# A change to a kernel

A Trainium2 kernel in raw Bass. Each change is traced through the code before it is run; then its result is given, and at the end why.

## The inputs

From the reference program:

~~~python
D_MODEL = 1024
BATCH = 1
SEQ = 512
DEPTH = 2
GRID_W = 64
CTX_LEN = 256
Q_BLOCK = 128
EPS = 1e-6
ROPE_BASE = 10000.0
H_A = 8
Q_LORA = 384
KV_LORA = 256
NOPE_A = 64
ROPE_A = 32
V_A = 64
H_B = 4
DH_B = 64
V_B = 2 * DH_B
D_FF = 2816
CONV_W = 3
QKV_B = H_B * 2 * DH_B
IN_W = Q_LORA + KV_LORA + ROPE_A + 3 * QKV_B + 2 * D_MODEL
N_EVEN = (DEPTH + 1) // 2
N_ODD = DEPTH // 2
POOL_WINDOWS = (2, 4, 8, 16)
POOL_GROUPS = 4
POOL_WIDTH = D_MODEL // 2
POOL_GDIM = POOL_WIDTH // POOL_GROUPS
SGU_GROUPS = 4
SGU_WIDTH = D_MODEL // 2
SGU_GDIM = SGU_WIDTH // SGU_GROUPS
SGU_CHUNK = 128
EVEN_IN = POOL_WIDTH + 2 * SGU_WIDTH
EVEN_MIX = POOL_WIDTH + SGU_WIDTH
NSA_HEADS = 8
NSA_KV_GROUPS = 2
NSA_HPG = NSA_HEADS // NSA_KV_GROUPS
NSA_HEAD_DIM = 64
NSA_WIDTH = NSA_HEADS * NSA_HEAD_DIM
NSA_KV_WIDTH = NSA_KV_GROUPS * NSA_HEAD_DIM
CMP_BLOCK = 32
CMP_STRIDE = 16
CMP_HIDDEN = 128
SEL_BLOCK = 64
SEL_TOPK = 16
WINDOW = 512
FORCE_SCORE = 1.0e4
ROPE_THETA = 500000.0
def setup_inputs(seed=0):
    out = dict(first_inputs(seed))
    for name, value in second_inputs(seed + 1).items():
        if name != "x":
            out[name + "_2"] = value
    return out
def setup_inputs(seed=0):
    import zlib
    import numpy as np
    out = dict(_drawn_inputs(seed))
    spreads = {}
    factors = {'g_mix': 8.0,
     'g_ffn': 3.745,
     'g_q': 8.0,
     'g_kv': 8.0,
     'lam_q1': 7.201,
     'lam_k1': 8.0,
     'lam_q2': 6.692,
     'lam_k2': 7.873,
     'g_sub': 8.0,
     'conv_b': 8.0,
     'ev_sgu_ln_b_2': 6.504,
     'od_cmp_k_pos_2': 8.0}
    for name, (base, spread) in spreads.items():
        noise = np.random.default_rng([zlib.crc32(name.encode()), seed]).standard_normal(out[name].shape)
        drawn = base * np.exp(spread * noise) if base else spread * noise
        out[name] = __import__('jax').numpy.asarray(drawn.astype(out[name].dtype))
    for name, factor in factors.items():
        out[name] = (out[name] * factor).astype(out[name].dtype)
    return out
~~~

## The kernel

This version passes the check below. Parts that the changes do not touch are left out, as marked.

~~~python
import itertools
import math
from contextlib import ExitStack
import numpy as np
from concourse import mybir
P = 128
D = 1024
DC = D // P
N_LAT, N_CTX = 512, 256
N_TOK = N_LAT + N_CTX
CTX, LAT = (0, N_CTX), (N_CTX, N_TOK)
DEPTH = 2
# ... lines 13 to 24 left out
Z_GB = Z_GA + D
# ... lines 26 to 56 left out
def blocks_of(name):
    def step(start, end, width):
        return [[(a, min(a + width, end))] for a in range(start, end, width)]
    if name == "w_ada":
        return step(0, 6 * D, 256)
    if name == "w_in":
# ... lines 63 to 66 left out
        return blocks + [[(Z_GA + a, Z_GA + a + P), (Z_GB + a, Z_GB + a + P)] for a in range(0, D, P)]
# ... lines 68 to 73 left out
    if name == "w_br":
        return [[(a, a + P), (D + a, D + a + P)] for a in range(0, D, P)]
    if name in ("w_up", "ffn_up"):
        return [[(a, a + P), (F + a, F + a + P)] for a in range(0, F, P)]
    if name in ("w_down", "ffn_down"):
        return step(0, D, P)
    if name in ("w_out", "ev_w_out", "od_w_out"):
        return step(0, D, 256)
# ... lines 82 to 90 left out
ROWS = {"w_ada": D, "w_in": D, "w_uq": Q_LORA, "w_ukv": KV_LORA, "w_br": 512, "w_out": D, "w_up": D,
        "w_down": F // 2, "ffn_up": D, "ffn_down": F // 2, "ev_w_in": D, "ev_w_out": D, "od_w_in": D, "od_w_out": D,
        "cmp_w1": CMP_BLOCK * NSA_D}
LAYERS = {n: 1 if n[:3] in ("ev_", "od_") else DEPTH for n in ROWS}
LAYERS["w_down"] = LAYERS["ffn_down"] = 2 * DEPTH
def block_table(name):
    nk, at, out = ROWS[name] // P, 0, []
    for _ in range(LAYERS[name]):
# ... lines 99 to 103 left out
VEC1 = [("g_mix", DC), ("g_ffn", DC), ("g_q", Q_LORA // P), ("g_kv", KV_LORA // P), ("g_sub", 1),
# ... lines 105 to 108 left out
    at, out = 0, {}
# ... lines 110 to 121 left out
class Signal:
    def __init__(self, sem, name, book, step):
        self.sem, self.name, self.step, self.count, self.at = sem, name, step, 0, {}
        self.known = book["counts"].get(name) if book else None
# ... lines 126 to 128 left out
        self.at[key] = self.count
        return self.sem, self.step
class Queue:
    def __init__(self):
        self.e, self.passed = None, {}
    def wait_ge(self, signal, *key):
        if signal.known is None:
            return
        self.wait_count(signal.sem, signal.name, signal.known[key] * signal.step)
    def wait_count(self, sem, name, n):
        if self.passed.get(name, 0) < n:
            self.passed[name] = n
            self.e.wait_ge(sem, n)
class Buffers:
    def __init__(self, name, views, book, signals):
        self.name, self.views, self.signals = name, views, signals
        self.n, self.where, self.held, self.given = 0, {}, [None] * len(views), {}
        self.known = book["places"].get(name) if book else None
        self.given_back = book["given"].get(name) if book else None
# ... lines 148 to 170 left out
class Layout:
    def __init__(self, arena, start, end):
        self.arena, self.at, self.end = arena, start, end
    def __call__(self, *shape, words=None):
        n = int(np.prod(shape))
        a = self.at
        self.at += n
        assert self.at <= self.end, (self.at, self.end)
        v = words(a, n) if words else self.arena[:, a:a + n]
        if len(shape) == 2:
            return v.rearrange("p (a b) -> p a b", a=shape[0])
        if len(shape) == 3:
            return v.rearrange("p (a b c) -> p a b c", a=shape[0], b=shape[1])
        return v
EARLY = (1, 3, 5, 7)
def early_gates(streams):
    return [(m, s, g) for m in EARLY for s, g in itertools.product(streams, range(2))]
GATE_AT = {2: ((3, 4, 6, 7), (10, 11, 13, 14), (17, 18, 19, 20), (21, 23, 24, 26)),
           1: ((3, 5), (7, 9), (11, 13), (15, 17))}
def split_order():
    out = []
    for l in range(DEPTH):
        out += [("w_in", l, b) for b in range(4)]
        out += [("w_uq", l, 0), ("w_ukv", l, 0), ("w_uq", l, 1)]
        out += [("w_in", l, b) for b in range(4, 6)]
        out.append(("w_in", l, 6))
        for h in range(1, H_B):
            out += [("w_in", l, 6 + h), ("w_in", l, 6 + H_B + EARLY[h - 1])]
        out.append(("w_in", l, 6 + H_B + EARLY[-1]))
        for m in range(DC):
            out += [("w_in", l, 6 + H_B + m)] * (m not in EARLY) + [("w_br", l, m)]
        out += [("w_out", l, b) for b in range(DC // 2)]
        for half in range(2):
            out += [("w_up", l, half * HALF_FC + m) for m in range(HALF_FC)]
            out += [("w_down", 2 * l + half, m) for m in range(DC)]
    for l in range(DEPTH):
        pre = ("ev", "od")[l]
        out += [(pre + "_w_in", 0, b) for b in range(len(blocks_of(pre + "_w_in")))]
        out += [(pre + "_w_out", 0, b) for b in range(DC // 2)]
        for half in range(2):
            out += [("ffn_up", l, half * HALF_FC + m) for m in range(HALF_FC)]
            out += [("ffn_down", 2 * l + half, m) for m in range(DC)]
    return out
HEADS = [("A", h) for h in range(H_A)] + [("B", h) for h in range(H_B)]
def pairs_of(streams):
    out = []
    for n, (kind, h) in enumerate(HEADS):
        for s in streams:
            for q0 in range(s[0], s[1], 2 * P):
                keys = N_TOK if s == LAT else N_CTX
# ... lines 221 to 233 stand in the diff
    slots = [(p["i"], c) for p in pairs for c in range(p["chunks"])]
    first = {i: x for x, (i, c) in enumerate(slots) if c == 0}
    per_head = len(pairs) // len(HEADS)
    def pieces(n):
        kind, h = HEADS[n]
        if kind == "A":
            steps = [[("a_q", n, h, s)] for s in streams] + [[("a_k", n, h, s)] for s in (LAT, CTX)]
            if h == 3:
                steps[len(streams) - 1].append(("prepare",))
            if h == H_A - 1:
                steps[-1] += [("prepare",), ("prepare",)]
            return steps
        steps = []
        if h == 0:
            for b in range(2):
                steps += [[("v_b", b, t)] for t in range(N_TOK // P)]
                steps[-1].append(("prepare",))
        steps += [[("b_qk", n, h, 0, s)] for s in streams] + [[("b_rope", n, h, 0)]]
        steps += [[("b_qk", n, h, 1, s)] for s in (LAT, CTX)] + [[("b_rope", n, h, 1)]]
        steps[-2].append(("prepare",))
        return steps
    plan = [dict(scores=[], pieces=[]) for _ in slots]
    start, at = [], 0
    for p in pairs:
        for a in range(2):
            t = 2 * p["i"] + a
            if p["i"] == 0:
                start.append(("scores", t))
                continue
            at = max(at, first[p["i"]] - 3 + a)
            plan[at]["scores"].append(("scores", t))
    scored = {t: x for x, slot in enumerate(plan) for _, t in slot["scores"]}
    for n in range(1, len(HEADS)):
        steps = pieces(n)
        lo = scored.get(2 * per_head * (n - 1) - 1, -1) + 1 if n > 1 else 0
        hi = scored[2 * per_head * n]
        for i, step in enumerate(steps):
            plan[lo + i * (hi - lo) // len(steps)]["pieces"].append(step)
    gates = [[] for _ in slots]
    second_kind = first[H_A * per_head]
    for x, of_chunk in zip(GATE_AT[len(streams)], EARLY):
        for y, key in zip(x, [(m, s, g) for m, s, g in early_gates(streams) if m == of_chunk]):
# ... lines 276 to 292 left out
    def of_norm(x, what):
        out.extend((what, y) for at, y in ob.get(what, ()) if at == x)
    for x, (i, c) in enumerate(slots):
# ... lines 296 to 316 left out
    for x, y in enumerate(values, len(slots)):
        of_values(x, *y)
        of_norm(x, "ob_square")
    for what in ("ob_sum", "ob_root", "ob_norm"):
        of_norm(len(slots) + len(values), what)
    return out
def build(nc, dram, out, book):
    with ExitStack() as ctx:
# ... lines 325 to 329 left out
        with nc.sbuf_tensor("split_inputs", [P, 2 * DC * N_TOK], F32R) as hs:
            pass
        hs_words = ctx.enter_context(nc.sbuf_tensor("inputs", [P, 2 * DC * N_TOK], F32))
        half_n = arena_n // 2
        with nc.sbuf_tensor("split_low", [P, half_n], F32R) as low, nc.sbuf_tensor("split_high", [P, half_n], F32R) as high:
            pass
        with nc.sbuf_tensor("before_hidden", [P, hid_at], F32), \
                nc.sbuf_tensor("split_hidden", [P, 2 * HALF_FC * N_TOK], F32R) as hid:
            pass
        def split_words(a, n):
            assert a + n <= half_n or a >= half_n, (a, n)
            return low[:, a:a + n] if a < half_n else high[:, a - half_n:a - half_n + n]
        arena = ctx.enter_context(nc.sbuf_tensor("arena", [P, arena_n], F32))
# ... lines 343 to 362 left out
        squared = signal("squared")
# ... lines 364 to 384 left out
        dotted = signal("ada_dotted")
        modded = signal("modded")
        added = signal("added")
        conv = signal("conv")
# ... lines 389 to 398 left out
        c_in, ident_in, wide_in, vec_in, lam_in, const_in = (
            load(n) for n in ("c", "ident", "wide", "vec", "lam", "const"))
# ... lines 401 to 411 left out
        common = Layout(arena, 0, arena_n)
# ... lines 413 to 418 left out
        wide = common(2, D)
        common_rows = common.at
        row_all = common(2 * T2)
        rstd_all = common(2 * T2)
        rstd = rstd_all.rearrange("p (a b) -> p a b", a=2)
        vec2 = common(DEPTH, NV2)
        vecx = common(NV2X)
        vec = common(DEPTH, NV1)
        common_end = common.at
        rows = buffers("row", [row_all[:, i * T2:(i + 1) * T2] for i in range(2)])
        lay = Layout(arena, common_end, arena_n)
# ... lines 430 to 435 left out
        lam_s = lay(DEPTH, 5)
        gsub_s = lay(DEPTH)
# ... lines 438 to 465 left out
        def raw_slot(key):
            return book["slots"][key] if book else 0
# ... lines 468 to 567 left out
        scratch = Layout(arena, region, arena_n)
        first_w = [scratch(SLOT) for _ in range(8)]
        junk = scratch(D)
        lam_q, lam_k, lam_p = scratch(2, 2, 64), scratch(2, 2, 64), scratch(2, 2, 64)
        mod_rows = [arena[:, region + i * T2:region + (i + 1) * T2] for i in range(2)]
        ffn_rows_at = hid_at + 2 * HALF_FC * N_TOK
        lam_inits = [0.8 - 0.6 * math.exp(-0.3 * l) for l in range(DEPTH)]
        STREAMS = (LAT, CTX)
        def tokens_of(l):
            return slice(LAT[0] if l == DEPTH - 1 else 0, N_TOK)
        def mine(l):
            return STREAMS[:1] if l == DEPTH - 1 else STREAMS
        def sp_setup():
            sp.e.dma_start(silu_c, dram["c_pair"].rearrange("(c p) t -> p c t", p=P)).then_inc(*c_in())
            sp.e.dma_start(ident, dram["ident"]).then_inc(*ident_in())
            for b in range(8):
# ... lines 584 to 586 left out
                if b == 0:
                    sp.e.dma_start(wide, dram["c_wide"]).then_inc(*wide_in())
# ... lines 589 to 618 left out
        def act_setup():
# ... lines 620 to 622 left out
            act.e.activation(wide, wide, ACT.Silu).then_inc(*activated("wide"))
# ... lines 624 to 633 left out
            act.wait_ge(dotted, "lam")
            act.e.activation(lam_s[:, :, 2:4], lam_s[:, :, 0:2], ACT.Exp).then_inc(*exped("lam"))
            act_prepare()
        def dve_setup():
            for _ in range(N_SLOTS):
                errand("raw")
            dve.wait_ge(activated, "wide")
            errand("store_wide")
            before = None
            for b in range(8):
# ... lines 644 to 646 left out
                for j in range(2):
                    for s in range(2):
                        if before:
                            dve.wait_ge(dotted, *before)
                        before = ("first", b, j, s)
                        dve.e.tensor_tensor_reduce(
                            junk, first_w[b][:, j * D:(j + 1) * D], wide[:, s, :], 1.0, 0.0, ALU.mult, ALU.add,
                            mods[0][:, 2 * b + j, s:s + 1]).then_inc(*dotted(*before))
# ... lines 655 to 657 left out
            dve.e.tensor_reduce(lam_s[:, :, 0:2], lam_p, AX.X, ALU.add).then_inc(*dotted("lam"))
            dve.wait_ge(exped, "lam")
            for l in range(DEPTH):
# ... lines 661 to 664 left out
            for l in range(DEPTH):
# ... lines 666 to 670 left out
            dve.wait_ge(dotted, *before)
            dve_prepare()
        def dve_mods(l, groups, streams):
            for g in groups:
                for s in range(streams):
                    v = mods[l][:, g * DC:(g + 1) * DC, s]
                    a = C1["b_ada"][0] + g * DC
                    dve.e.tensor_tensor(v, v, vec[:, l, a:a + DC], ALU.add).then_inc(*modded("bias", l, g, s))
        def dve_gain(l, which, g, gname, streams):
            a = C1[gname][0]
            for s in range(streams):
                dve.wait_ge(modded, "bias", l, g, s)
                dve.e.scalar_tensor_tensor(
                    out=gain[:, which, :, s], in0=mods[l][:, g * DC:(g + 1) * DC, s], scalar=1.0,
                    in1=vec[:, l, a:a + DC], op0=ALU.add, op1=ALU.mult).then_inc(*modded("gain", l, which, s))
        mod_y = {which: buffers(f"mod_{which}", v) for which, v in
                 ((0, mod_rows), (1, [arena[:, ffn_rows_at + i * T2:ffn_rows_at + (i + 1) * T2] for i in range(2)]))}
# ... lines 688 to 715 left out
        head_lay = Layout(arena, half_n0, arena_n)
# ... lines 717 to 719 left out
        wide_rows = Layout(arena, head_lay.at, arena_n)
        PR = head_lay(3, N_TOK)
        PT = [head_lay(2, 4 * P, words=split_words) for _ in range(2)]
        spare = Layout(arena, wide_at, wide_at + 2 * D)
        PT.append(spare(2, 4 * P, words=split_words))
        ROWS6 = [PR[:, j, :] for j in range(3)] + [row_all[:, 0:N_TOK], rstd_all[:, 0:N_TOK], spare(N_TOK)]
# ... lines 726 to 729 left out
        low_lay = Layout(arena, region, half_n0)
        OS_A = low_lay(2, 2 * P)
        QT = low_lay(T2)
        KRF = arena[:, region:region + N_TOK]
        VB = Layout(arena, half_n0, arena_n)(6, H_B, 2 * P, words=split_words)
        P2 = Layout(arena, half_n0 + 6 * H_B * 2 * P, half_n0 + (CQ.shape[2] + 2) * 2 * N_TOK)(2, N_TOK)
        VA = Layout(arena, common_end, common_end + DC * N_TOK)(6, H_A, P, words=split_words)
        x_lay = Layout(arena, common_end, common_end + DC * N_TOK)
# ... lines 738 to 1239 left out
                elif what == "turn":
                    i, c = at
                    if c == 0:
                        if pairs[i]["kind"] == "A":
                            for t in (2 * i, 2 * i + 1):
                                st = stats[:, t % n_stat, :]
                                dve.wait_ge(exped, l, t, 0)
                                dve.e.reciprocal(st[:, 4:5], st[:, 2:3]).then_inc(*stat("inverse", l, t))
                    hi, lo = (PT[dve_chunks[i, c] % 3][:, j, :] for j in range(2))
                    dve.wait_ge(w_half, "turn", l, i, c)
                    dve.e.tensor_tensor(lo, banks.at("turn", l, i, c), hi.bitcast(F32), ALU.subtract).then_inc(
                        *banks.back(("turn", l, i, c), taken, "turn", l, i, c))
                elif what == "values":
                    i, c = at
                    p = pairs[i]
                    if c < p["chunks"] - 1:
                        continue
                    dve.wait_ge(copied, "o", l, i)
                    if p["kind"] == "A":
                        dst = OS_A[0:V_A, i % 2, :]
                        dve.e.tensor_tensor(dst, o[0:V_A, :], dst, ALU.add).then_inc(*halves_sum("o", l, i))
                        dve.wait_ge(halves_sum, "o", l, i)
                        dve.e.tensor_tensor(dst, dst, inv[0:V_A, :], ALU.mult).then_inc(
                            *banks.back(("o", l, i), scaled, "o", l, i))
                        errand("store_o", l, i)
                    else:
                        dst = OS_B[:, p["n"] % 2, pair_cols(p)]
                        dve.e.tensor_tensor(dst, dst, inv, ALU.mult).then_inc(*banks.back(("o", l, i), scaled, "o", l, i))
                elif what == "gate_out":
                    errand("store_gate", l, *at)
                elif what == "ob_norm":
                    n, = at
                    dst = OS_B[:, n % 2, tokens_of(l)]
                    dve.wait_ge(rooted, "ob", l, n)
                    dve.e.scalar_tensor_tensor(out=dst, in0=dst, scalar=gsub_s[:, l:l + 1], in1=SQ_B[:, n % 2, tokens_of(l)],
                                               op0=ALU.mult, op1=ALU.mult).then_inc(*normed("ob", l, n))
                    errand("store_ob", l, n)
            errand("load_wide", l)
        dots = []
        def ada_load(slots, part):
            n = sum(1 for _ in part["loads"])
# ... lines 1281 to 1287 stand in the diff
                if n == len(part["halves"]):
                    return
                al, b, j, streams = part["halves"][n]
                part["done"].append(n)
                dve.wait_ge(wide_back, dve_layer[0])
                dve.wait_ge(ada_in[slots[n % len(slots)]], al, b, j)
                for s in range(streams):
                    if dots:
                        dve.wait_ge(dotted, *dots[-1])
                    dots.append((al, b, j, s))
                    dve.e.tensor_tensor_reduce(rstd_all, ADA[slots[n % len(slots)]], wide[:, s, :], 1.0, 0.0, ALU.mult,
                                               ALU.add, mods[al][:, 2 * b + j, s:s + 1]).then_inc(*dotted(*dots[-1]))
                ada_load(slots, part)
        dve_layer = [0]
        merge_lay = Layout(arena, half_n0, arena_n)
        OH = merge_lay(2, 8, N_TOK, words=split_words)
        PG = merge_lay(4, N_TOK)
        OT = [merge_lay(N_TOK) for _ in range(3)]
# ... lines 1306 to 1312 stand in the diff
            pairs = pairs_of(mine(l))
            for i in (len(pairs) - 2, len(pairs) - 1):
                pe.wait_ge(scaled, "o", l, i)
            for s in mine(l):
                pe.wait_ge(logged, "ob", l, len(HEADS) - 1, s)
            for m in range(DC):
                if m not in EARLY:
                    w = pe_block("w_in", l, 6 + H_B + m)
                    for s in mine(l):
                        for g in range(2):
                            pe_gate(l, m, s, g, w, turn6.next())
                w = pe_block("w_br", l, m)
                for s in mine(l):
                    n = s[1] - s[0]
                    for g in range(2):
                        ps = banks.take(pe, "branch", l, m, s, g, place=turn6.next())
                        o = [(OH[:, 0, 4 * g + k, s[0]:s[1]], OH[:, 1, 4 * g + k, s[0]:s[1]]) for k in range(4)]
                        mm3(ps[:, 0:n], [(w(k, g * P, (g + 1) * P), o[k]) for k in range(4)],
                            [(taken, "o", l, 4 * g + k) for k in range(4)]).then_inc(*product("branch", l, m, s, g))
                        pe_ends(("w_br", l, m), "branch", l, m, s, g)
        def act_merge(l):
            steps = merge_steps(l)
            at = tokens_of(l)
            for k in range(8):
                act.wait_ge(o_in[k % 3], l, k)
                act.e.activation(OH[:, 0, k, at], OT[k % 3][:, at], ACT.Copy).then_inc(*w_half("o", l, k))
            for i, (m, s) in enumerate(steps):
                n = s[1] - s[0]
                if m in EARLY:
                    act.wait_ge(gate_in[i % 2], l, m, s)
                for g in range(2):
                    sg = PG[:, 2 * (i % 2) + g, 0:n]
                    if m in EARLY:
                        act.e.activation(sg, sg, ACT.Sigmoid).then_inc(*gated(l, m, s, g))
                        continue
                    if i > 1:
                        act.wait_ge(added, "merge", l, *steps[i - 2])
                    act.wait_ge(product, "gate", l, m, s, g)
                    act.e.activation(sg, banks.at("gate", l, m, s, g)[:, 0:n], ACT.Sigmoid).then_inc(
                        *banks.back(("gate", l, m, s, g), gated, l, m, s, g))
                if s != mine(l)[-1]:
# ... lines 1354 to 1364 left out
        def act_merged(l, chunks):
            for k in chunks:
                for s in mine(l):
                    act.wait_ge(added, "merge", l, k, s)
                    act.e.activation(h_part(k, *s)[0], MG[:, k, s[0]:s[1]], ACT.Copy).then_inc(*h_hi(("merged", l), s, k))
        def dve_merged(l, chunks):
            for k in chunks:
                for s in mine(l):
                    hi, lo = h_part(k, *s)
                    dve.wait_ge(h_hi, ("merged", l), s, k)
                    dve.e.tensor_tensor(lo, MG[:, k, s[0]:s[1]], hi.bitcast(F32), ALU.subtract).then_inc(
                        *h_lo(("merged", l), s, k))
        def dve_merge(l):
            at = tokens_of(l)
            for k in range(3):
                errand("load_o", l, k)
            for k in range(8):
                dve.wait_ge(w_half, "o", l, k)
                dve.e.tensor_tensor(OH[:, 1, k, at], OT[k % 3][:, at], OH[:, 0, k, at].bitcast(F32), ALU.subtract).then_inc(
                    *taken("o", l, k))
                if k + 3 < 8:
                    errand("load_o", l, k + 3)
            part = dict(halves=ada_halves(l, "merge"), loads=[], done=[])
            dve_layer[0] = l
            for _ in ADA_MERGE:
                ada_load(ADA_MERGE, part)
            steps = merge_steps(l)
            def load_gate(i):
                if i < len(steps) and steps[i][0] in EARLY:
                    errand("load_gate", l, i)
            load_gate(0), load_gate(1)
            shares = [3 * (s == LAT) + 2 * (s == CTX) if m not in EARLY and m < LAST_GATE else 0 for m, s in steps]
            for i, (m, s) in enumerate(steps):
                n = s[1] - s[0]
                if s == mine(l)[0] and m not in EARLY:
                    dve_prepare()
                if m == LAST_GATE and s == mine(l)[0]:
                    dve_merged(l, range(SOON))
                for g in range(2):
                    sg = PG[:, 2 * (i % 2) + g, 0:n]
                    dve.wait_ge(gated, l, m, s, g)
                    dve.wait_ge(product, "branch", l, m, s, g)
                    dve.e.tensor_tensor(sg, sg, banks.at("branch", l, m, s, g)[:, 0:n], ALU.mult).then_inc(
                        *banks.back(("branch", l, m, s, g), scaled, "branch", l, m, s, g))
                load_gate(i + 2)
                if s == mine(l)[-1] and m < DC - 1:
# ... lines 1411 to 1417 stand in the diff
                pool.wait_ge(gate_out[j], l, len(early_gates(mine(l))) - 4 + j)
            for i, (m, s) in enumerate(merge_steps(l)):
                n = s[1] - s[0]
                pool.wait_ge(scaled, "branch", l, m, s, 1)
                pool.e.tensor_tensor(MG[:, m, s[0]:s[1]], PG[:, 2 * (i % 2), 0:n], PG[:, 2 * (i % 2) + 1, 0:n], ALU.add
                                     ).then_inc(*added("merge", l, m, s))
        def act_split(site, s, src, ready):
            for k in range(DC):
                hi, _ = h_part(k, *s)
                act.wait_ge(*ready(k))
                act.e.activation(hi, src(k), ACT.Copy).then_inc(*h_hi(site, s, k))
        def dve_split(site, s, src, part=h_part):
            for k in range(0, DC, 2):
                hi, lo = part(k, *s)
                dve.wait_ge(h_hi, site, s, k)
                dve.e.tensor_tensor(lo, src(k), hi.bitcast(F32), ALU.subtract).then_inc(*h_lo(site, s, k))
        def pool_split(site, s, src, part=h_part):
            for k in range(1, DC, 2):
                hi, lo = part(k, *s)
                pool.wait_ge(h_hi, site, s, k)
                pool.e.tensor_tensor(lo, src(k), hi.bitcast(F32), ALU.subtract).then_inc(*pool_lo(site, s, k))
        def split_gates(site, s):
            return [((h_lo, pool_lo)[k % 2], site, s, k) for k in range(DC)]
        def pe_out(l):
            for pair in range(DC // 2):
                w = pe_block("w_out", l, pair)
                for j in range(2):
                    m = 2 * pair + j
                    for s in mine(l):
                        ps = banks.take(pe, "out", l, m, s, place=turn6.next())
                        mm3(ps[:, 0:s[1] - s[0]], [(w(k, j * P, (j + 1) * P), h_part(k, *s)) for k in range(DC)],
                            [(h_lo, ("merged", l), s, k) for k in range(DC)]).then_inc(*product("out", l, m, s))
                pe_ends(("w_out", l, pair), "out", l, 2 * pair + 1, mine(l)[-1])
            for i, s in enumerate(mine(l)):
                pe_square_summed(("x1", l), s, DC, s[1] - s[0], i)
        def last_dot(l, stage):
            al, b, j, streams = ada_halves(l, stage)[-1]
            return al, b, j, streams - 1
        def act_out(l):
            steps = merge_steps(l)
            for m, s in steps:
# ... lines 1459 to 1465 stand in the diff
                act_log(("x1", l), s, DC, s[1] - s[0], i, D)
            for i, s in enumerate(mine(l)):
# ... lines 1468 to 1473 stand in the diff
                i = mine(l).index(s)
                x = X[:, m, s[0]:s[1]]
                dve.wait_ge(x_back[m // 4 * 4, s], l)
                dve.wait_ge(product, "out", l, m, s)
# ... lines 1478 to 1491 stand in the diff
            return [(half, m, s) for half in range(2) for m in range(HALF_FC) for s in mine(l)]
        def pe_ffn(l):
            for half in range(2):
                for m in range(HALF_FC):
                    w = pe_block("w_up", l, half * HALF_FC + m)
                    side = [(l, half, m, LAT, g) for g in range(2)] if (half, m) == (0, 0) else []
                    dst_of = [banks.take(pe, "up", *key, place=turn6.next()) for key in side]
                    if side:
                        last = mm3_side([(ps, [(w(k, g * P, (g + 1) * P), h_part(k, *LAT)) for k in range(DC)])
                                         for g, ps in enumerate(dst_of)], h_gates(l, 1, LAT))
                        for key, ins in zip(side, last):
                            ins.then_inc(*product("up", *key))
                    for s in mine(l):
                        for g in range(2):
                            if (l, half, m, s, g) in side:
                                continue
                            ps = banks.take(pe, "up", l, half, m, s, g, place=turn6.next())
                            mm3(ps[:, 0:s[1] - s[0]], [(w(k, g * P, (g + 1) * P), h_part(k, *s)) for k in range(DC)],
                                h_gates(l, 1, s)).then_inc(*product("up", l, half, m, s, g))
                    pe_ends(("w_up", l, half * HALF_FC + m), "up", l, half, m, mine(l)[-1], 1)
                for m in range(DC):
                    w = pe_block("w_down", 2 * l + half, m)
                    for s in mine(l):
                        ps = banks.take(pe, "down", l, half, m, s, place=turn6.next())
                        mm3(ps[:, 0:s[1] - s[0]], [(w(k, 0, P), hid_part(k, *s)) for k in range(HALF_FC)],
                            [(multiplied_lo, l, half, k, s) for k in range(HALF_FC)]).then_inc(
                            *product("down", l, half, m, s))
                    pe_ends(("w_down", 2 * l + half, m), "down", l, half, m, mine(l)[-1])
            for i, s in enumerate(mine(l)):
                pe_square_summed(("x2", l), s, DC, s[1] - s[0], i)
        def act_ffn(l):
            steps = up_steps(l)
            for i, (half, m, s) in enumerate(steps):
                n = s[1] - s[0]
                if s == LAT:
                    act_prepare()
                for g in range(2):
                    ch = g * FC + half * HALF_FC + m
                    y = Y2[g][:, i % 2, 0:n]
                    if i > 1:
                        act.wait_ge(multiplied_lo, l, *steps[i - 2])
                    else:
                        act.wait_ge(h_lo, l, 1, mine(l)[-1], DC - 1)
                    act.wait_ge(product, "up", l, half, m, s, g)
                    act.e.activation(y, banks.at("up", l, half, m, s, g)[:, 0:n], ACT.Identity, bias=vc(l, "conv_b", ch),
                                     scale=vc(l, "conv_w", 2 * FC + ch)).then_inc(*copied("up", l, half, m, s, g))
                ya = Y2[0][:, i % 2, 0:n]
                act.wait_ge(conv, "up", l, half, m, s, 0)
                act.e.activation(ya, ya, ACT.Silu).then_inc(*activated("up", l, half, m, s))
                hi, _ = hid_part(m, *s)
                if half == 1:
                    act.wait_ge(product, "down", l, 0, DC - 1, s)
                act.wait_ge(added, "up", l, half, m, s)
                act.e.activation(hi, ya, ACT.Copy).then_inc(*hid_hi(l, half, m, s))
                if (half, m, s) == (0, HALF_FC - 1, mine(l)[-1]):
                    for _ in range(DC):
                        act_prepare()
            for m in range(DC):
                act_prepare()
                for j, s in enumerate(mine(l)):
                    act.wait_ge(conv, "down", l, 1, m, s)
                    act.wait_ge(dotted, *last_dot(l, "ffn"))
                    act.wait_ge(h_lo, l, 1, mine(l)[-1], DC - 1)
                    act_square_summed(("x2", l), s, m, DC, s[1] - s[0], j, X[:, m, s[0]:s[1]])
        def dve_ffn(l):
            part = dict(halves=ada_halves(l, "ffn"), loads=[], done=[])
            ada_load(ADA_FFN, part)
            for i, (half, m, s) in enumerate(up_steps(l)):
                n = s[1] - s[0]
                if s == LAT:
                    dve_prepare()
                for g in range(2):
                    ch = g * FC + half * HALF_FC + m
                    ps, y = banks.at("up", l, half, m, s, g), Y2[g][:, i % 2, 0:n]
                    dve.wait_ge(copied, "up", l, half, m, s, g)
                    dve.e.scalar_tensor_tensor(out=y[:, 1:n], in0=ps[:, 0:n - 1], scalar=vc(l, "conv_w", ch), in1=y[:, 1:n],
                                               op0=ALU.mult, op1=ALU.add).then_inc(*conv_part("up", l, half, m, s, g))
                    dve.wait_ge(conv_part, "up", l, half, m, s, g)
                    dve.e.scalar_tensor_tensor(out=y[:, 0:n - 1], in0=ps[:, 1:n], scalar=vc(l, "conv_w", 4 * FC + ch),
                                               in1=y[:, 0:n - 1], op0=ALU.mult, op1=ALU.add).then_inc(
                        *banks.back(("up", l, half, m, s, g), conv, "up", l, half, m, s, g))
                hi, lo = hid_part(m, *s)
# ... lines 1574 to 1581 stand in the diff
                        dve_mods(l, [5], len(mine(l)))
                        dve.wait_ge(modded, "bias", l, 5, len(mine(l)) - 1)
                    dve_down(l, half)
        def dve_down(l, half):
            for m in range(DC):
                dve_prepare()
                for i, s in enumerate(mine(l)):
                    x = X[:, m, s[0]:s[1]]
                    dve.wait_ge(product, "down", l, half, m, s)
                    dve.e.scalar_tensor_tensor(out=x, in0=banks.at("down", l, half, m, s)[:, 0:s[1] - s[0]],
                                               scalar=mod(l, 5, m, i), in1=x, op0=ALU.mult, op1=ALU.add).then_inc(
                        *banks.back(("down", l, half, m, s), conv, "down", l, half, m, s))
        def pool_ffn(l):
            for i, (half, m, s) in enumerate(up_steps(l)):
                n = s[1] - s[0]
                ya, yb = (Y2[g][:, i % 2, 0:n] for g in range(2))
                pool.wait_ge(activated, "up", l, half, m, s)
                pool.wait_ge(conv, "up", l, half, m, s, 1)
                pool.e.tensor_tensor(ya, ya, yb, ALU.mult).then_inc(*added("up", l, half, m, s))
            for m, s in merge_steps(l):
                pool_square_summed(("x2", l), s, m, DC, s[1] - s[0], mine(l).index(s))
        def act_roots(site, l):
            for i, s in enumerate(mine(l)):
                act_log((site, l), s, DC, s[1] - s[0], i, D)
            for i, s in enumerate(mine(l)):
                act_root((site, l), s, s[1] - s[0], i)
        X1 = X
        X2 = Layout(arena, arena_n - DC * T2, arena_n)(DC, T2)
        mixer_end = arena_n - DC * T2
        lay2 = Layout(arena, common_end + DC * N_TOK, arena_n)
        con2 = lay2(NK2)
        assert lay2.at <= hid_at
        work1 = (common_end, common_end + DC * N_TOK)
        work2 = (lay2.at, mixer_end)
        MX = Layout(arena, common_end, common_end + DC * T2)(DC, T2)
        HIDS2 = hid[:, 0:2 * HALF_FC * T2].rearrange("p (s c t) -> p s c t", s=2, c=HALF_FC)
        pre_rows = Layout(arena, common_end + DC * T2, work1[1])
        pre_y = buffers("pre", [pre_rows(T2) for _ in range(2)])
        GLU = Layout(arena, hid_at + 2 * HALF_FC * T2, mixer_end)(2, T2)
        rot_lay = Layout(arena, hid_at + 2 * HALF_FC * T2 + 2 * T2, mixer_end)
        posf = rot_lay(T2)
        rot_tmp = [rot_lay(T2) for _ in range(3)]
        cosn, sinn, cosr, sinr = (wide[:, s, a:a + T2] for s in range(2) for a in (0, T2))
# ... lines 1625 to 1648 left out
        def act_x_squares(site, ready):
# ... lines 1650 to 1652 left out
            act_log(site, ALL, DC, T2, 0, D)
# ... lines 1654 to 1714 left out
        def act_out_linear(name, site):
# ... lines 1716 to 1721 left out
            act_log(site, ALL, DC, T2, 0, D)
# ... lines 1723 to 1726 left out
        ev1, ev2 = Layout(arena, *work1), Layout(arena, *work2)
# ... lines 1728 to 1860 left out
        def pe_glu(l, site):
# ... lines 1862 to 1874 left out
            pe_square_summed(("ffn", l), ALL, DC, T2, 0)
        def act_glu(l):
# ... lines 1877 to 1893 left out
            for c in range(DC):
                act_prepare()
                act.wait_ge(conv, "glu_down", l, c)
                act_square_summed(("ffn", l), ALL, c, DC, T2, 0, MX[:, c, :])
            act_log(("ffn", l), ALL, DC, T2, 0, D)
            act_root(("ffn", l), ALL, T2, 0)
# ... lines 1900 to 1977 left out
        od1, od2 = Layout(arena, *work1), Layout(arena, *work2)
# ... lines 1979 to 1994 left out
        tmp1 = Layout(arena, *work1)
# ... lines 1996 to 2001 left out
        NPT.append(Layout(arena, odd_at - 3 * T2, odd_at - T2)(2, T2, words=split_words))
        PCT = [split_words(common_rows + i * 2 * T2, 2 * T2).rearrange("p (h q) -> p h q", h=NSA_H)
               for i in range(2)]
        ret1, ret2 = Layout(arena, *work1), Layout(arena, odd_at, mixer_end)
# ... lines 2006 to 2262 left out
        def nsa_order(engine):
# ... lines 2264 to 2270 left out
            for x in range(min(at.values()), len(chunk_list) + 2):
                slot = dict(scores=[("scores", i) for i in at if at[i] == x],
# ... lines 2273 to 2281 left out
                order = dict(pe="scores turn cmp values fill", dve="scores weigh turn cmp values late",
                             act="turn values scores weigh cmp late")[engine]
                for part in order.split():
                    out += slot[part]
# ... lines 2286 to 2610 left out
        loads, slots = itertools.count(), {}
        def sp_errand(what, *rest):
            if what == "raw":
                n = next(loads)
# ... lines 2615 to 2619 left out
                slot = slots[key] = n if n < N_SLOTS else slots[freed[n - N_SLOTS]]
# ... lines 2621 to 2640 left out
            elif what == "load_gate":
# ... lines 2642 to 2646 left out
                if i > 1:
                    sp.wait_ge(added, "merge", l, *merge_steps(l)[i - 2])
# ... lines 2649 to 2653 left out
            elif what == "store_wide":
                sp.wait_ge(activated, "wide")
                sp.e.dma_start(wide_store, wide.rearrange("p a b -> p (a b)")).then_inc(*wide_out())
            elif what == "load_wide":
# ... lines 2658 to 2660 left out
                sp.e.dma_start(wide.rearrange("p a b -> p (a b)"), wide_store).then_inc(*wide_back(l))
            elif what == "ada":
                i, (l, b, j), last = rest
                if last:
                    sp.wait_ge(dotted, *last[0:3], last[3] - 1)
# ... lines 2666 to 2669 left out
                sp.e.dma_start(ADA[i], flat("w_ada", l, b)[:, j * D:(j + 1) * D]).then_inc(*ada_in[i](l, b, j))
# ... lines 2671 to 2712 left out
        wide_store = nc.dram_tensor("wide_store", (P, 2 * D), F32).ap()
# ... lines 2714 to 2716 left out
        def vector_program():
            dve_setup()
            for l in range(DEPTH):
                if l:
                    dve.wait_ge(dotted, l, 7, 1, 1)
                dve_mods(l, [0, 1], 2)
                dve_gain(l, 0, 1, "g_mix", 2)
# ... lines 2724 to 2734 left out
            for l in range(DEPTH):
# ... lines 2736 to 2741 left out
                dve_post_norm(("ffn", l), l, "ffn_post")
        def tensor_program():
            pe_setup()
            for l in range(DEPTH):
# ... lines 2746 to 2750 left out
            for l in range(DEPTH):
# ... lines 2752 to 2756 left out
        def scalar_program():
            act_setup()
            act_roots("x0", 0)
            for l in range(DEPTH):
# ... lines 2761 to 2768 left out
            for l in range(DEPTH):
                act_x_squares(f"mix_{l}", lambda c: (added, ("ffn", 0), c) if l else (normed, "final", c))
# ... lines 2771 to 2776 left out
        def pool_program():
            pool_setup()
            for l in range(DEPTH):
# ... lines 2780 to 2782 left out
            for l in range(DEPTH):
# ... lines 2784 to 2786 left out
                pool_summed(("ffn", l))
                pool_post_norm(("ffn", l))
        def sync_program():
# ... lines 2790 to 2792 left out
            sp.wait_ge(added, ("ffn", DEPTH - 1), DC - 1)
# ... lines 2794 to 2816 left out
        return {"counts": {name: s.at for name, s in signals.items()},
                "places": {ring.name: ring.where for ring in rings},
                "given": {ring.name: ring.given for ring in rings},
                "ended": ended, "slots": slots}
# ... lines 2821 to 2837 left out
        a, _ = cols[name]
# ... lines 2839 to 2861 left out
    half = NSA_ROPE // 2
# ... lines 2863 to 2903 left out
def lay_out(i):
    f = {k: np.asarray(v) for k, v in i.items()}
    out = {}
    two = range(DEPTH)
# ... lines 2908 to 2910 left out
    out["w_ada"] = np.concatenate([
        (b.reshape(DC, P, 256).transpose(1, 0, 2) if l == 0 and i in ADA_ON_PE else b.T.reshape(2, P, D).transpose(1, 0, 2)
# ... lines 2913 to 2944 left out
def kernel(**inputs):
# ... lines 2946 to 2949 left out
    for _ in range(2):
# ... lines 2951 to 2954 left out
        out = nc.dram_tensor("out_dram", (D, T2), F32, kind="ExternalOutput").ap()
# ... lines 2956 to 2958 left out
~~~

## The check

Each version is built for the chip and then run in the instruction-level simulator with its race detector on. The run must end, and the outputs must be finite and agree with the reference within bounds. A version can fail by a data race, a semaphore race, a deadlock, NaN or inf, wrong values, a read of memory that it has not written, or a refusal by the build. The simulator fills memory that was never written with NaN and refuses most reads of bytes that still belong to an earlier tile.

## Change 1, to the kernel above

~~~diff
--- before.py
+++ after.py
@@ -221,13 +221,12 @@
                 out.append(dict(n=n, kind=kind, h=h, s=s, q0=q0, keys=keys, chunks=keys // (2 * P), i=len(out)))
     return out
 def ada_halves(layer, stage):
-    streams = 1 if layer == DEPTH - 1 else 2
-    if stage == "merge":
-        return [(layer, b, j, streams) for b in range(8, 20) for j in range(2)]
-    out = [(layer, b, j, streams) for b in range(20, 24) for j in range(2)]
-    if layer < DEPTH - 1:
-        out += [(layer + 1, b, j, 2) for b in range(8) for j in range(2)]
-    return out
+    def halves(of_layer, start, end, streams):
+        return [(of_layer, b, j, streams) for b in range(start, end) for j in range(2)]
+    if layer == DEPTH - 1:
+        return halves(layer, 20, 24, 1) if stage == "ffn" else []
+    return {"merge": halves(layer, 8, 16, 2), "out": halves(layer, 16, 20, 2),
+            "ffn": halves(layer, 20, 24, 2) + halves(layer + 1, 0, 8, 2) + halves(layer + 1, 8, 20, 1)}[stage]
 def head_items(layer):
     streams = [LAT] if layer == DEPTH - 1 else [LAT, CTX]
     pairs = pairs_of(streams)
@@ -1281,7 +1280,7 @@
             if n < len(part["halves"]):
                 part["loads"].append(n)
                 errand("ada", slots[n % len(slots)], part["halves"][n][0:3], part["halves"][n - len(slots)]
-                       if n >= len(slots) else None)
+                       if n >= len(slots) else part["in_slot"][n] if "in_slot" in part else None)
         def dve_ada(slots, part, count):
             for _ in range(count):
                 n = len(part["done"])
@@ -1306,7 +1305,7 @@
         MG = Layout(arena, common_end, common_end + DC * N_TOK)(DC, N_TOK)
         after_o = Layout(arena, merge_lay.at - 3 * N_TOK, arena_n)
         ADA = [row_all, after_o(D), after_o(D)]
-        ADA_MERGE, ADA_FFN = (0, 1, 2), (0,)
+        ADA_MERGE, ADA_OUT, ADA_FFN = (0, 1, 2), (1, 2), (0,)
         def merge_steps(l):
             return [(m, s) for m in range(DC) for s in mine(l)]
         def pe_merge(l):
@@ -1411,7 +1410,7 @@
                     dve_prepare()
                 dve_ada(ADA_MERGE, part, len(part["halves"]) * sum(shares[0:i + 1]) // sum(shares) - len(part["done"]))
                 if (m, s) == (LAST_GATE - 1, mine(l)[-1]):
-                    dve_mods_rest(l)
+                    dve_mods_rest(l, [2, 3] if part["halves"] else [2, 3, 4])
             dve_merged(l, range(SOON, DC))
         def pool_merge(l):
             for j in range(4):
@@ -1459,7 +1458,8 @@
                 if s == LAT and m % 2 == 0:
                     act_prepare()
                 i = mine(l).index(s)
-                act.wait_ge(dotted, *last_dot(l, "merge"))
+                if ada_halves(l, "merge"):
+                    act.wait_ge(dotted, *last_dot(l, "merge"))
                 act.wait_ge(conv, "out", l, m, s)
                 act_square_summed(("x1", l), s, m, DC, s[1] - s[0], i, X[:, m, s[0]:s[1]])
             for i, s in enumerate(mine(l)):
@@ -1468,6 +1468,12 @@
                 act_root(("x1", l), s, s[1] - s[0], i)
         def dve_out(l):
             errand("load_x", l)
+            part = dict(halves=ada_halves(l, "out"), loads=[], done=[])
+            if part["halves"]:
+                in_slot = dict((n % 3, half) for n, half in enumerate(ada_halves(l, "merge")))
+                part["in_slot"] = [in_slot[i] for i in ADA_OUT]
+                for _ in ADA_OUT:
+                    ada_load(ADA_OUT, part)
             for m, s in merge_steps(l):
                 if s == LAT and m % 2 == 0:
                     dve_prepare()
@@ -1478,14 +1484,19 @@
                 dve.e.scalar_tensor_tensor(out=x, in0=banks.at("out", l, m, s)[:, 0:s[1] - s[0]], scalar=mod(l, 2, m, i),
                                            in1=x, op0=ALU.mult, op1=ALU.add).then_inc(
                     *banks.back(("out", l, m, s), conv, "out", l, m, s))
+                if s == mine(l)[-1]:
+                    dve_ada(ADA_OUT, part, 1)
+            if part["halves"]:
+                dve_mods_rest(l, [4])
         def pool_out(l):
             for m, s in merge_steps(l):
                 pool_square_summed(("x1", l), s, m, DC, s[1] - s[0], mine(l).index(s))
-        def dve_mods_rest(l):
+        def dve_mods_rest(l, groups):
             streams = len(mine(l))
-            dve.wait_ge(dotted, *last_dot(l, "merge"))
-            dve_mods(l, [2, 3, 4], streams)
-            dve_gain(l, 1, 4, "g_ffn", streams)
+            dve.wait_ge(dotted, l, 4 * groups[-1] + 3, 1, streams - 1)
+            dve_mods(l, groups, streams)
+            if groups[-1] == 4:
+                dve_gain(l, 1, 4, "g_ffn", streams)
         ffn_lay = Layout(arena, ffn_rows_at, arena_n)
         Y2 = [ffn_lay(2, N_LAT) for _ in range(2)]
         def up_steps(l):
@@ -1574,8 +1585,9 @@
                 dve.wait_ge(hid_hi, l, half, m, s)
                 dve.e.tensor_tensor(lo, Y2[0][:, i % 2, 0:n], hi.bitcast(F32), ALU.subtract).then_inc(
                     *multiplied_lo(l, half, m, s))
-                if i:
-                    dve_ada(ADA_FFN, part, 1)
+                half_n = len(up_steps(l)) // 2
+                due = i if i < half_n else half_n - 1 - (half_n - 1 - len(part["halves"])) * (i - half_n + 1) // half_n
+                dve_ada(ADA_FFN, part, due - len(part["done"]))
                 if (m, s) == (HALF_FC - 1, mine(l)[-1]):
                     if half == 0:
                         dve.wait_ge(dotted, l, 23, 1, len(mine(l)) - 1)
~~~

### Trace

1. Hunks in order.
 - `ada_halves`: redistributes the w_ada halves over three stages. Layer 1 has none in merge or out.
 - `ada_load`: the first loads of a stage may carry a predecessor from `part["in_slot"]`, which reaches `sp.wait_ge(dotted, ...)`.
 - `ADA_OUT = (1, 2)`: two slots over the `after_o` bytes.
 - `dve_merge`: calls `dve_mods_rest` with groups [2, 3], or [2, 3, 4] where merge has no halves.
 - `act_out`: the wait on `last_dot(l, "merge")` becomes conditional.
 - `dve_out`: loads ADA halves, issues one half per m, then group 4 and the gain. It touches `rstd_all`, `ADA[1]`, `ADA[2]`, `wide`, `mods` and `dotted`.
 - `dve_mods_rest`: takes groups, and does the gain only if group 4 is last.
 - `dve_ffn`: new pacing by `due`.

2. Coverage of the halves. One block gives two columns, so a group of 8 columns is 4 blocks. Layer 0: merge has blocks 8..15 (16 halves), out 16..19 (8), ffn 20..23 (8) plus layer 1's 0..7 (16) and 8..19 (24), 48 in all. Layer 1: ffn has 20..23 (8 halves, one stream). Every block appears once. Layer 1's groups 2 to 4 are read with `streams = len(mine(1)) = 1`, and blocks 8..19 of layer 1 are dotted with one stream. The key `dotted, 1, 19, 1, 0` therefore exists. For layer 0 the keys are (0, 15, 1, 1) and (0, 19, 1, 1), which also exist. Closed.

3. Are the pacing counts right? F = 2816 gives HALF_FC = 11. Layer 0 has 44 steps, with `half_n` = 22. In trips 0 to 21 `due = i`, so 8 halves are done at i = 8, ahead of the wait on block 23 at i = 21. At i = 22, `-27 * 1 // 22` is -2 and due = 23. At i = 43 it is -27 and due = 48, so all are done before `dve_down(l, 1)`. Layer 1 has `half_n` = 11: 8 are done at i = 8, and at i = 10 the count of 2 returns at `if n == len(part["halves"])`. At i = 21 due is 8 and the count is 0. No dot is missing when `act.wait_ge(dotted, *last_dot(l, "ffn"))` stands.

4. Does merge survive with an empty list? For l = 1 `ada_load` tests `n < len(part["halves"])`, 0 < 0, and issues nothing. `dve_ada` gets 0 * ... // sum(shares) - 0 = 0 trips. `act_out` skips `last_dot`, which would index an empty list. Both close.

5. Are the slots reused in order? Merge's 16 halves in 3 slots leave n = 15 in slot 0, 13 in slot 1 and 14 in slot 2. The dict keeps the last of each, so `in_slot[1]` is half 13 and `in_slot[2]` is half 14. The loads of n = 0, 1 in `dve_out` wait on those dots; n = 2 waits on n = 0's dot, and so on. The reads wait on `ada_in[slot]` with their own key. An errand is issued only after the dot it waits on has been issued by the Vector engine, so no cycle of waits appears here. The later users of the `after_o` bytes stand partly in lines left out.

6. `mod(l, 2, m, i)` in `dve_out` reads group 2 after its bias add on the same engine. Formerly `dve_gain` in the same call waited on `modded, "bias", l, 4, s`, whose count also covered group 2. For layer 0 that wait now comes only after `dve_out`'s loop. Does anything else order the read? The Trainium skill's VectorE page says the drain does not make a same-engine read-after-write safe and that a semaphore does, or an intervening instruction. Many Vector instructions intervene. The wait on `product, "out"` also leads through PE's gates on `h_lo`, whose later increments come from Vector instructions after the bias add. The skill describes the Vector queue as strict FIFO. This place is weakened but plausibly covered, so it stays a lesser suspicion.

7. What does the new dot write besides `mods`? The call is `tensor_tensor_reduce(rstd_all, ADA[...], wide[:, s, :], ...)`: the full elementwise result goes into `rstd_all`, 2 * T2 words. In merge and ffn this scratch write was fenced from ScalarE by `act.wait_ge(dotted, *last_dot(...))` before the squares and the log of the norm. Now eight such halves run inside `dve_out`, one after each `s == mine(l)[-1]`.

8. Trips by hand for layer 0, with `mine(0)` = (LAT, CTX). At m = 0, after the update of (0, CTX), half n = 0 (block 16, j = 0) is dotted. At m = 4, n = 4 (block 18, j = 0). At m = 7, the update of (7, CTX) increments `conv`, and only then come the two dots of n = 7 (block 19, j = 1, s = 0 and 1), each about 1024 fp32 elements into `rstd_all`.

9. What does ScalarE do then? `act_out` waits on `last_dot(l, "merge")`, block 15, already met, and on `conv, "out", 7, CTX`. It squares X, then `act_log(("x1", l), s, DC, ...)` runs for both streams, and `act_root(("x1", l), s, ..., i)` follows. Their bodies are left out, but `rstd = rstd_all.rearrange("p (a b) -> p a b", a=2)` is two rows indexed by the stream, and both calls carry that index i. The reciprocal root so lands in `rstd_all`.

10. Is there an edge from the dots of n = 7 to those writes? ScalarE's chain is the squares, PE's sum and the sum's product, with the pool's part through `pool_square_summed`. All of it starts from `conv` (7, CTX), which the Vector engine increments before issuing the dots. No printed wait on `last_dot(l, "out")` exists in `act_out`; the hunk there changes only the merge wait. The Vector side waits on `dotted` (19, 1, 1) in `dve_mods_rest(l, [4])`, but this holds the Vector engine, not ScalarE. The dot's own waits are `wide_back`, `ada_in` and the previous dot, none of which follows the root. The overview page of the Trainium skill says engines run in parallel unless a semaphore stands between them. So two writers of `rstd_all` are unordered, and a late dot could also overwrite the root.

11. Could the order hold by time? The last half's load is issued only after dot n = 5, and its dots take two passes over 1024 words, while ScalarE needs only squares, sum and log after `conv`. The times are comparable, and an order by time is no edge.

12. Weighing. Coverage, pacing, empty lists and slot reuse close. The missing `modded` wait of step 6 is a second, weaker place of the same kind. The unordered writes of `rstd_all` between the last Vector dots of the out stage and ScalarE's log or root of "x1" in layer 0 are the main expectation, subject to the unprinted bodies of `act_log` and `act_root`. The forecast is a data race in SBUF.

Verdict before the run: it fails with a data race (chance of passing: 20 in 100).

### Result

The version failed with a data race.

~~~text
RaceCondition: Single-core race (core 0)
WRITE(arena) without proper synchronization with prior op WRITE(arena) which is Activation instruction #504, but this WRITE is only synchronized with Activation instructions through #503.
Prior Instruction I-25639 : ACT Activation wait:S[conv]>=1 out=[dt.float32@arena_set+7477:[[36800, 128], [1, 512]]] in=[dt.float32@arena_set+9361:[[36800, 128], [1, 512]], 0, 1, 0] func=ActivationFunctionType.Square  update:S[squared]++1
Current Instruction I-1447 : DVE TENSOR_TENSOR_REDUCE wait:S[ada_1_loaded]>=96 out=[dt.float32@arena_set+7477:[[36800, 128], [1, 1024]], dt.float32@arena_set+16978:[[36800, 128], [1, 1]]] in=[dt.float32@arena_set+33760:[[36800, 128], [1, 1024]], dt.float32@arena_set+4405:[[36800, 128], [1, 1024]], 0, 1] isa_opcode=174 verify=True op_name=TENSOR_TENSOR_REDUCE rd1_en=True subdim=0 shape=CustomDveShape.TTSS imm2=0.0 row=1 perf_max=0 stateful=False 
~~~

## Trying a fix

The current instruction is a Vector dot with output `rstd_all`, words 7477 to 8500, after slot 1's load. The prior one, ScalarE's #504, is the first Square of "x1": it waits for `conv` and writes 512 words at 7477. So a norm's squares already use `rstd_all`, while steps 9 to 12 suspected only its log and root. At m = 0 the Vector engine increments `conv`, then the added line `dve_ada(ADA_OUT, part, 1)` dots into the same words, with no edge to the Square. All eight trips offend, and a late dot would spoil a sum. Squares must follow the last out dot. Waiting inside the loop would deadlock: `dve_prepare` at m = 2 needs ScalarE's second `act_prepare`. So the four prepares go first, as in `act_ffn`. This needs no new scratch space and also orders log and root.

~~~diff
--- before.py
+++ after.py
@@ -1455,10 +1455,10 @@
         def act_out(l):
             steps = merge_steps(l)
+            for _ in range(DC // 2):
+                act_prepare()
+            if ada_halves(l, "out"):
+                act.wait_ge(dotted, *last_dot(l, "out"))
             for m, s in steps:
-                if s == LAT and m % 2 == 0:
-                    act_prepare()
                 i = mine(l).index(s)
-                if ada_halves(l, "merge"):
-                    act.wait_ge(dotted, *last_dot(l, "merge"))
                 act.wait_ge(conv, "out", l, m, s)
                 act_square_summed(("x1", l), s, m, DC, s[1] - s[0], i, X[:, m, s[0]:s[1]])
~~~

In layer 0 every Square, log and root now follows dot (0, 19, 1, 1), which also covers the merge dots. Layer 1 has no halves there and skips the wait. The count stays at four prepares, each reached with fewer waits before it, and the Vector loop seems to need nothing else from ScalarE. Left-out bodies of `act_prepare` and the norm could still hide a cycle, or a second race over the slots of `ADA_OUT`; a pass is likely. Chance of passing: 77 in 100.

The patched version passed the check.

The pass confirms that holding the "x1" squares behind the out dots removes the race: a cure. It gives up those squares' overlap with the out loop. No run tested the prepares' move alone; that a wait inside the loop "would deadlock" guesses at left-out bodies. "each reached with fewer waits before it" is false of the first `act_prepare`, which already led the loop. The patched version was not run on a chip.

## Why change 1 failed

The deciding rule comes from the message and from the overview page of the Trainium skill: engines run in parallel unless a semaphore stands between them. Before the change the out stage had no dots, and ScalarE's wait on `last_dot(l, "merge")` fenced the earlier ones off. A chip could be harmed: the discarded products can replace a square that the norm still sums, though the reading lines are left out.

The trace in hindsight. The outcome was right, but the pair was not. Step 7 decided it, naming the `rstd_all` scratch write and the fence that merge and ffn had before the squares.

Step 12 is false in "the last Vector dots of the out stage and ScalarE's log or root of "x1"" as the main expectation: the message names the first out dot and a Square. Step 8 had that dot at m = 0, but step 9 let the Square go by without its output. Step 10 is false in "All of it starts from `conv` (7, CTX)": the Square in the message waits only for the first `conv`, that of (0, LAT).

Steps 9 to 11 rested on the left-out bodies of `act_log` and `act_root`; whether that second pair also races was not run, and the patched version orders those calls behind the dots as well. Step 6's place is unchanged in the patched version, which the race detector accepted; that agrees with step 6 keeping it as a lesser suspicion.

To carry over. When work with a discarded full-width output moves into a stage where another engine is active, find every other read and write of that scratch in the new stage from its first trip on, and the semaphore that orders each.
